# A change to a kernel

A Trainium2 kernel in Tile for eight cores. Each change is traced through the code before it is run; then its result is given, and at the end why.

## The inputs

From the reference program:

~~~python
D_MODEL = 1024
BATCH = 1
SEQ = 512
DEPTH = 1
N_HEADS_ATTN = 8
HEAD_DIM = 64
V_DIM = 2 * HEAD_DIM
QK_WIDTH = N_HEADS_ATTN * 2 * HEAD_DIM
ATTN_WIDTH = N_HEADS_ATTN * V_DIM
Q_BLOCK = 128
N_BUCKETS = 32
MAX_DISTANCE = 128
CONV_WIDTH = D_MODEL
CONV_K = 3
IN_SPLITS = (QK_WIDTH, 2 * QK_WIDTH, 2 * QK_WIDTH + ATTN_WIDTH,
             2 * QK_WIDTH + ATTN_WIDTH + CONV_WIDTH,
             2 * QK_WIDTH + ATTN_WIDTH + 2 * CONV_WIDTH,
             2 * QK_WIDTH + ATTN_WIDTH + 3 * CONV_WIDTH,
             2 * QK_WIDTH + ATTN_WIDTH + 3 * CONV_WIDTH + D_MODEL)
IN_COLS = 2 * QK_WIDTH + ATTN_WIDTH + 3 * CONV_WIDTH + 2 * D_MODEL
N_GROUPS = 4
EXPERTS_PER_GROUP = 8
N_EXPERTS = N_GROUPS * EXPERTS_PER_GROUP
TOP_K_IN_GROUP = 2
D_EXPERT = 512
EXPERT_BLOCK = 128
LN_EPS = 1e-5
DN_ALPHA = (2 * DEPTH) ** 0.25
DN_BETA = (8 * DEPTH) ** -0.25
kernel_name = "hybrid_diffattn_shortconv_hmoe_deepnorm"
_drawn_inputs = setup_float32
def setup_float32(seed: int = 0) -> dict:
    key = jax.random.key(0)
    ks = jax.random.split(key, 24)
    def nrm(k, shape, scale):
        return jax.random.normal(k, shape, jnp.float32) * scale
    L, D = DEPTH, D_MODEL
    return {
        "x": nrm(ks[0], (BATCH, SEQ, D), 1.0),
        "ln0_g": 1.0 + nrm(ks[1], (D,), 0.02),
        "ln0_b": nrm(ks[2], (D,), 0.02),
        "rel_table": nrm(ks[3], (N_BUCKETS, N_HEADS_ATTN), 0.5),
        "w_in": nrm(ks[4], (L, D, IN_COLS), D ** -0.5),
        "gate_b": nrm(ks[5], (L, 2, D), 0.1),
        "lam_vecs": nrm(ks[6], (L, 4, HEAD_DIM), 0.1),
        "subln_g": 1.0 + nrm(ks[7], (L, V_DIM), 0.02),
        "w_attn_proj": nrm(ks[8], (L, ATTN_WIDTH, D), ATTN_WIDTH ** -0.5),
        "conv_w": nrm(ks[9], (L, CONV_K, CONV_WIDTH), CONV_K ** -0.5),
        "w_conv_proj": nrm(ks[10], (L, CONV_WIDTH, D), CONV_WIDTH ** -0.5),
        "w_out": nrm(ks[11], (L, D, D), D ** -0.5 * DN_BETA),
        "ln1_g": 1.0 + nrm(ks[12], (L, D), 0.02),
        "ln1_b": nrm(ks[13], (L, D), 0.02),
        "w_rg": nrm(ks[14], (L, D, N_GROUPS), D ** -0.5),
        "b_rg": nrm(ks[15], (L, N_GROUPS), 0.01),
        "w_re": nrm(ks[16], (L, D, N_EXPERTS), D ** -0.5),
        "b_re": nrm(ks[17], (L, N_EXPERTS), 0.01),
        "w1": nrm(ks[18], (L, N_EXPERTS, D, D_EXPERT), D ** -0.5),
        "w3": nrm(ks[19], (L, N_EXPERTS, D, D_EXPERT), D ** -0.5),
        "w2": nrm(ks[20], (L, N_EXPERTS, D_EXPERT, D), D_EXPERT ** -0.5 * DN_BETA),
        "ln2_g": 1.0 + nrm(ks[21], (L, D), 0.02),
        "ln2_b": nrm(ks[22], (L, D), 0.02),
    }
def setup_float32(seed=0):
    import zlib
    import numpy as np
    out = dict(_drawn_inputs(seed))
    spreads = {}
    factors = {'gate_b': 3.258,
     'subln_g': 8.0,
     'b_rg': 192.974,
     'b_re': 21.298,
     'ln2_g': 20.432,
     'ln2_b': 21.196}
    for name, (base, spread) in spreads.items():
        noise = np.random.default_rng([zlib.crc32(name.encode()), seed]).standard_normal(out[name].shape)
        drawn = base * np.exp(spread * noise) if base else spread * noise
        out[name] = __import__('jax').numpy.asarray(drawn.astype(out[name].dtype))
    for name, factor in factors.items():
        out[name] = (out[name] * factor).astype(out[name].dtype)
    return out
def setup_inputs():
    return {k: jnp.asarray(v).astype(jnp.bfloat16) for k, v in setup_float32(0).items()}
~~~

## The kernel

This version passes the check below. Parts that the changes do not touch are left out, as marked.

~~~python
import numpy as np
import ml_dtypes
import concourse.bass as bass
from concourse import mybir
BF = mybir.dt.bfloat16
F32 = mybir.dt.float32
ALU = mybir.AluOpType
AF = mybir.ActivationFunctionType
AX = mybir.AxisListType
ALPHA = 2.0 ** 0.25
EPS = 1e-5
GROUPS = [list(range(8))]
def input_shard_spec():
    return {"rel_table": (None, ("core_a", "core_b", "hbm")), "x": (None, ("core_a", "core_b", "hbm"), None)}
def _bucket_onehot():
    oh = np.zeros((33, 640), np.float32)
    for u in range(640):
        rel = 511 - u
        if rel < 0:
            oh[32, u] = 1.0
            continue
        if rel < 16:
            b = rel
        else:
            v = np.float32(np.log(np.float32(rel) / np.float32(16))) / np.float32(np.log(8.0)) * np.float32(16)
            b = min(16 + int(v), 31)
        oh[b, u] = 1.0
    return oh
def _constants():
    cb = np.zeros((128, 512), np.float32)
    cb[:, 0:128] = np.eye(128)
    cb[:, 128:256] = np.eye(128)[::-1]
    cb[:, 256:384] = np.triu(np.ones((128, 128)), 1)
    cb[:, 384:512] = 1.0
    cf = np.zeros((128, 128 * 3 + 16), np.float32)
    cf[:, 0:128] = np.eye(128)
    i = np.arange(128)
    cf[:, 128:256] = (i[:, None] + 64) % 128 == i[None, :]
    cf[:, 256:384] = ALPHA * np.eye(128)
    cf[:, 384:400] = np.tile(np.arange(4) * 128.0 + 1.0, 4)[None, :]
    return cb.astype(ml_dtypes.bfloat16), cf
def kernel(tc, ins, outs):
    nc = tc.nc
# ... lines 44 to 56 left out
    vec_d = nc.dram_tensor("k_vec", [1, 640], BF)
    with tc.sbuf_pool(name="w", bufs=1) as wp, tc.sbuf_pool(name="s", bufs=1) as sp, \
            tc.sbuf_pool(name="r", bufs=3) as rp, tc.psum_pool(name="ps", bufs=1) as pp, \
            tc.manual_schedule(engines={mybir.EngineType.PE, mybir.EngineType.Activation, mybir.EngineType.DVE, mybir.EngineType.Pool}):
        PTAGS = [("S", 3), ("pj", 2), ("S", 3), ("pj", 2), ("S", 3), ("o", 1)]
        pctr = [0]
        def ps_tag(tag, bufs, shape=(128, 512), dt=F32):
            return pp.tile(list(shape), dt, name="p" + tag, tag=tag, bufs=bufs)
        def mm_ps():
            tag, n = PTAGS[pctr[0] % 6]
            pctr[0] += 1
            return ps_tag(tag, n)
        def s_ps():
            return ps_tag("S", 3)
        def pj_ps():
            return ps_tag("pj", 2)
        def tp_ps(shape, dt=BF):
            return pp.tile(list(shape), dt, name="tp", tag="tp", bufs=2)
        bulk = []
        def bulk_dma(out, in_, depth=2):
            d = nc.sync.dma_start(out=out, in_=in_)
            if len(bulk) >= depth:
                tc.add_manual_dep(d.ins, bulk[-depth].ins.name, mybir.DependencyInfo(mybir.DependencyClass.Sync, mybir.DependencyReason.DATA), reason="bulk throttle")
            bulk.append(d)
            return d
        mhalf = sp.tile([128, 1], F32, name="mhalf")
        nc.gpsimd.memset(mhalf[:], -0.5)
        x64 = sp.tile([64, 1024], BF, name="x64", tag="B8")
        nc.sync.dma_start(out=x64[:], in_=x[0, :, :])
        rowsA = sp.tile([16, 128], BF, name="rowsA")
        for k, nm in enumerate(["ln0_g", "ln0_b"]):
            nc.scalar.dma_start(out=rowsA[k * 8:(k + 1) * 8, :], in_=ins[nm][:].rearrange("(c p) -> c p", p=128))
        cb = sp.tile([128, 512], BF, name="cb")
        nc.scalar.dma_start(out=cb[:], in_=cb_d[:, :])
        ident = cb[:, 0:128]
        jrev = cb[:, 128:256]
        tri = cb[:, 256:384]
        ones = cb[:, 384:512]
        tab = sp.tile([33, 1], BF, name="tab")
        nc.vector.memset(tab[32:33, :], -1e30)
        nc.scalar.dma_start(out=tab[0:32, :], in_=ins["rel_table"][:, :])
        oh = sp.tile([33, 640], BF, name="oh", tag="oh")
        nc.scalar.dma_start(out=oh[:], in_=oh_d[:, :])
        rows = sp.tile([64, 128], BF, name="rows")
        nc.vector.memset(rows[:], 0.0)
        warm = sp.tile([128, 1], F32, name="warm")
        nc.scalar.activation(out=warm[:], in_=mhalf[:], func=AF.Exp)
        win = wp.tile([128, 8, 8, 128], BF, name="win", tag="win")
        def win_dma(sidx, depth=3):
            return bulk_dma(win[:, sidx, :, :],
                            w_in[0, :, bass.ds(pid * 128 + sidx * 1024, 128)].rearrange("(c p) n -> p c n", p=128), depth=depth)
        for sidx in (1, 0, 2):
            win_dma(sidx)
        xo = sp.tile([128, 512], BF, name="xo")
        for h in range(2):
            nc.sync.dma_start(out=xo[h * 64:(h + 1) * 64, :], in_=x[0, :, h * 512:(h + 1) * 512])
        cf = sp.tile([128, 400], F32, name="cf")
        nc.gpsimd.dma_start(out=cf[:], in_=cf_d[:, :])
        vrows = sp.tile([4, 512], BF, name="vrows")
# ... lines 116 to 118 left out
        vsel = sp.tile([8, 4, 128], BF, name="vsel")
        nc.gpsimd.dma_start(out=vsel[:], in_=vs_d[:, :, :])
        lamv = sp.tile([128, 4, 64], BF, name="lamv")
        nc.gpsimd.dma_start(out=lamv[:], in_=ins["lam_vecs"][0, :, :].partition_broadcast(128))
        def rsqrt(dst, var, eps):
            n = var.shape[0]
            tmp = rp.tile([128, 1], F32, name="rs_tmp")
            nc.vector.tensor_scalar(out=tmp[:n], in0=var, scalar1=eps, scalar2=None, op0=ALU.add)
            return nc.gpsimd.tensor_tensor(out=dst, in0=tmp[:n], in1=mhalf[:n], op=ALU.pow)
        wrb = sp.tile([128, 8, 36], BF, name="wrb")
        brow = sp.tile([1, 36], BF, name="brow")
        vrows2 = sp.tile([8, 512], BF, name="vrows2")
        def warm_pe(n):
            ps = pj_ps()
            for _ in range(n):
                nc.tensor.matmul(ps[:], lhsT=ident, rhs=cb[:], start=True, stop=True)
        st0 = sp.tile([64, 2, 6], F32, name="st0")
        for h in range(2):
            nc.vector.bn_stats(out=st0[:, h, :], in_=x64[:, h * 512:(h + 1) * 512])
        mv0 = sp.tile([64, 2], F32, name="mv0")
        nc.vector.bn_aggr(out=mv0[:], in_=st0[:])
        rs00 = sp.tile([64, 1], F32, name="rs00")
        pow0 = rsqrt(rs00[:], mv0[:, 1:2], EPS)
        parA = sp.tile([128, 16], F32, name="parA")
        prowA = tp_ps([128, 16])
        nc.tensor.transpose(prowA[:], rowsA[:], ident[:16, :16])
        nc.scalar.copy(out=parA[:], in_=prowA[:])
        n64 = sp.tile([64, 1024], BF, name="n64", tag="C8")
        hown = sp.tile([128, 8, 64], BF, name="hown")
        hT = sp.tile([128, 8, 512], BF, name="hT", tag="A8")
        with tc.collective(replica_groups=GROUPS, shared_outs=[hT[:]], sems=2) as cc:
# ... lines 150 to 152 left out
            for h in range(2):
                tpn = tp_ps([128, 4, 64])
                for k in range(4):
                    nc.tensor.transpose(tpn[:, k, :], n64[:, (h * 4 + k) * 128:(h * 4 + k + 1) * 128], ident[:64, :64])
                for k in range(4):
                    c = h * 4 + k
                    if h == 0:
                        nc.scalar.activation(out=hown[:, c, :], in_=tpn[:, k, :], func=AF.Identity, scale=parA[:, c:c + 1], bias=parA[:, 8 + c:9 + c])
                    else:
                        lastev = nc.vector.tensor_scalar(out=hown[:, c, :], in0=tpn[:, k, :], scalar1=parA[:, c:c + 1], scalar2=parA[:, 8 + c:9 + c], op0=ALU.mult, op1=ALU.add)
                incs.append(cc.remote_dma_broadcast_einops(hT[:, h * 4:(h + 1) * 4, :].rearrange("p c (r t) -> p c r t", r=8), hown[:, h * 4:(h + 1) * 4, :], remote_sem=cc.sems[h], repeat="R p c t -> S p c R t"))
            vps = s_ps()
            vps2 = s_ps()
            nc.tensor.matmul(vps[0:1, :], lhsT=tab[:, :], rhs=oh[:, 0:512], start=True, stop=True)
            nc.tensor.matmul(vps2[0:1, 0:128], lhsT=tab[:, :], rhs=oh[:, 512:640], start=True, stop=True)
            vec = sp.tile([1, 640], BF, name="vec")
            nc.vector.tensor_copy(vec[:, 0:512], vps[0:1, :])
            vcp = nc.vector.tensor_copy(vec[:, 512:640], vps2[0:1, 0:128])
            nc.gpsimd.dma_start(out=vec_d[:, :], in_=vec[:])
            for k, nm in enumerate(["ln1_g", "ln1_b"]):
                nc.gpsimd.dma_start(out=rows[16 + k * 8:24 + k * 8, :], in_=ins[nm][0, :].rearrange("(c p) -> c p", p=128))
            nc.gpsimd.dma_start(out=rows[32:33, :], in_=ins["subln_g"][0:1, :])
            hank = sp.tile([128, 512], BF, name="hank")
# ... lines 176 to 187 left out
        for i, sidx in enumerate((4, 5, 3, 6, 7)):
            d = win_dma(sidx)
            if i == 0:
                tc.add_manual_dep(d.ins, vcp.ins.name, mybir.DependencyInfo(mybir.DependencyClass.Sync, mybir.DependencyReason.DATA), reason="bulk after gather")
        identf = cf[:, 0:128]
        swap = cf[:, 128:256]
        alphai = cf[:, 256:384]
        gofs = cf[:, 384:400]
        iota1t = sp.tile([128, 512], F32, name="iota1t")
        iota1 = iota1t[:]
        def big(nm, key, tag):
            t = wp.tile([128, 8, 1024], BF, name=nm, tag=tag)
            for k in range(4):
                bulk_dma(t[:, 2 * k:2 * k + 2, :], ins[key][0, k * 256:(k + 1) * 256, :].rearrange("(c p) n -> p c n", p=128))
            return t
        wcp = big("wcp", "w_conv_proj", "wcp")
        wap = big("wap", "w_attn_proj", "wap")
        wot = big("wot", "w_out", "wot")
        w13 = []
        w2s = []
        for e in range(4):
            a = wp.tile([128, 2, 8, 512], BF, name=f"w13_{e}", tag=("w13a", "w13b", "wap", "win")[e])
            if e % 2 == 0:
                w2t = wp.tile([128, 2, 4, 1024], BF, name=f"w2_{e}", tag=("w2a", "wcp")[e // 2])
            b = w2t[:, e % 2, :, :]
            for k in range(2):
                for q in range(2):
                    bulk_dma(a[:, k, 4 * q:4 * q + 4, :], ins["w1" if k == 0 else "w3"][0, bass.ds(pid + e * 8, 1), q * 512:(q + 1) * 512, :].rearrange("e (c p) n -> p (e c) n", p=128))
            for q in range(2):
                bulk_dma(b[:, 2 * q:2 * q + 2, :], ins["w2"][0, bass.ds(pid + e * 8, 1), q * 256:(q + 1) * 256, :].rearrange("e (c p) n -> p (e c) n", p=128))
            w13.append(a)
            w2s.append(b)
        def vec_ps(k, alloc=None):
            ps = (alloc or mm_ps)()
            if k < 2:
                nc.tensor.matmul(ps[:], lhsT=vsel[0:4, k, :], rhs=vrows[:], start=True, stop=True)
            else:
                nc.tensor.matmul(ps[:], lhsT=vsel[0:8, k - 2, :], rhs=vrows2[:], start=True, stop=True)
            return ps
        def proj(sidx):
            ps = pj_ps()
            for c in range(8):
                nc.tensor.matmul(ps[:], lhsT=win[:, sidx, c, :], rhs=hT[:, c, :], start=(c == 0), stop=(c == 7))
            return ps
        snd1 = sp.tile([128, 8, 3, 64], BF, name="snd1", tag="G4")
        snd2 = sp.tile([128, 8, 64], BF, name="snd2")
        rcv1 = sp.tile([128, 8, 3, 64], BF, name="rcv1", tag="P4")
        rcv2 = sp.tile([128, 8, 64], BF, name="rcv2")
        qT = sp.tile([128, 512], BF, name="qT")
        kT = sp.tile([128, 512], BF, name="kT")
        v = sp.tile([128, 4, 128], BF, name="v")
        A = {}
        def at_scores(i):
            n = (i + 1) * 128
            es, lsum = [], []
            for hh in range(2):
                sps = s_ps()
                nc.tensor.matmul(sps[:, :n], lhsT=jrev, rhs=hank[:, (3 - i) * 128:512], start=True, stop=False)
                nc.tensor.matmul(sps[:, :n], lhsT=qT[hh * 64:(hh + 1) * 64, i * 128:(i + 1) * 128], rhs=kT[hh * 64:(hh + 1) * 64, :n], start=False, stop=True)
                nm = rp.tile([128, 1], F32, name=f"nm{hh}")
                nc.vector.tensor_reduce(out=nm[:], in_=sps[:, :n], axis=AX.X, op=ALU.max, negate=True)
                e = rp.tile([128, 512], BF, name=f"e{hh}", bufs=2)
                l = rp.tile([128, 1], F32, name=f"l{hh}")
# ... lines 251 to 254 left out
        def at_mix(i):
            n = (i + 1) * 128
            es, lsum = A[i]
            r2 = rp.tile([128, 1], F32, name="r2")
            nc.vector.reciprocal(r2[:], lsum[1][:])
            co = rp.tile([128, 1], F32, name="co")
            nc.vector.scalar_tensor_tensor(out=co[:], in0=lsum[0][:], scalar=nlam[:], in1=r2[:], op0=ALU.mult, op1=ALU.mult)
            a = rp.tile([128, 512], BF, name="a", bufs=2)
            nc.vector.scalar_tensor_tensor(out=a[:, :n], in0=es[1][:, :n], scalar=co[:], in1=es[0][:, :n], op0=ALU.mult, op1=ALU.add)
            l2e = rp.tile([128, 1], F32, name="l2e")
            nc.vector.tensor_scalar(out=l2e[:], in0=lsum[0][:], scalar1=lsum[0][:], scalar2=EPS, op0=ALU.mult, op1=ALU.mult)
            A[i] = (a, l2e)
        def at_tr(i):
            n = (i + 1) * 128
            a, l2e = A[i]
            tp = tp_ps([128, 512])
            for j in range(i + 1):
                nc.tensor.transpose(tp[:, j * 128:(j + 1) * 128], a[:, j * 128:(j + 1) * 128], ident)
            aT = rp.tile([128, 512], BF, name="aT", bufs=2)
            nc.scalar.copy(out=aT[:, :n], in_=tp[:, :n])
            A[i] = (aT, l2e)
        def at_av(i):
# ... lines 277 to 280 left out
            sq = rp.tile([128, 128], F32, name="sq")
            ss = rp.tile([128, 1], F32, name="ss")
            nc.scalar.activation(out=sq[:], in_=ops[:, :128], func=AF.Square, accum_out=ss[:])
            ms = rp.tile([128, 1], F32, name="ms")
            nc.vector.scalar_tensor_tensor(out=ms[:], in0=ss[:], scalar=1.0 / 128, in1=l2e[:], op0=ALU.mult, op1=ALU.add)
            rr = rp.tile([128, 1], F32, name="rr")
            nc.gpsimd.tensor_tensor(out=rr[:], in0=ms[:], in1=mhalf[:], op=ALU.pow)
            A[i] = (ops, rr)
        def at_on(i):
            ops, rr = A[i]
            on = rp.tile([128, 128], BF, name="on")
            nc.scalar.activation(out=on[:], in_=ops[:, :128], func=AF.Copy, scale=rr[:])
            A[i] = on
        def at_out(i):
            tpo = tp_ps([128, 128])
            nc.tensor.transpose(tpo[:], A[i][:], ident)
            nc.vector.tensor_scalar(out=snd2[:, 2 * i:2 * i + 2, :], in0=tpo[:].rearrange("p (s t) -> p s t", s=2), scalar1=sg8[:], scalar2=None, op0=ALU.mult)
        def ln_stats(srcs, name):
            m = len(srcs)
            st = rp.tile([128, 2, m, 6], F32, name=name + "st")
# ... lines 301 to 305 left out
            mv = sp.tile([128, 2], F32, name=name + "mv")
            nc.vector.bn_aggr(out=mv[:], in_=st[:].rearrange("p a m s -> p (a m) s"))
            rs = sp.tile([128, 1], F32, name=name + "rs")
            rsqrt(rs[:], mv[:, 1:2], EPS)
            return mv, rs
        lp = sp.tile([128, 2, 64], F32, name="lp")
        lv = lamv[:].rearrange("p (a b) d -> p a b d", b=2)
        nc.vector.tensor_tensor(out=lp[:], in0=lv[:, :, 0, :], in1=lv[:, :, 1, :], op=ALU.mult)
        ls = sp.tile([128, 2], F32, name="ls")
        nc.vector.tensor_reduce(out=ls[:], in_=lp[:], axis=AX.X, op=ALU.add)
        le = sp.tile([128, 2], F32, name="le")
        nc.scalar.activation(out=le[:], in_=ls[:], func=AF.Exp)
        nlam = sp.tile([128, 1], F32, name="nlam")
        nc.vector.tensor_tensor(out=nlam[:], in0=le[:, 1:2], in1=le[:, 0:1], op=ALU.subtract)
        nc.vector.tensor_scalar(out=nlam[:], in0=nlam[:], scalar1=-0.2, scalar2=None, op0=ALU.add)
        st2 = sp.tile([64, 2], F32, name="st2")
# ... lines 322 to 328 left out
        st2b = sp.tile([128, 2], F32, name="st2b")
        nc.vector.tensor_copy(st2b[:], rps[:, 0:2])
        res0 = sp.tile([128, 512], F32, name="res0")
# ... lines 332 to 338 left out
        par = sp.tile([128, 64], F32, name="par")
        nc.vector.tensor_copy(par[:], prow[:])
        g1c, b1c = (par[:, k * 8:(k + 1) * 8] for k in range(2, 4))
        sg8 = sp.tile([128, 1], F32, name="sg8")
        nc.vector.tensor_scalar(out=sg8[:], in0=par[:, 32:33], scalar1=0.8, scalar2=None, op0=ALU.mult)
        hgb = sp.tile([128, 2], F32, name="hgb")
        nc.vector.tensor_scalar(out=hgb[:], in0=par[:, 33:35], scalar1=0.5, scalar2=None, op0=ALU.mult)
        cw = par[:, 35:38]
        nc.gpsimd.iota(iota1, pattern=[[1, 512]], base=1, channel_multiplier=0, allow_small_or_imprecise_dtypes=True)
# ... lines 348 to 351 left out
        def gate(k):
            psg = proj(6 + k)
            th = rp.tile([128, 512], F32, name="th", tag="th", bufs=2)
            nc.scalar.activation(out=th[:], in_=psg[:], func=AF.Tanh, scale=0.5, bias=hgb[:, k:k + 1])
            nc.vector.tensor_scalar(out=snd1[:, :, k, :], in0=th[:].rearrange("p (s t) -> p s t", s=8), scalar1=0.5, scalar2=0.5, op0=ALU.mult, op1=ALU.add)
# ... lines 357 to 364 left out
        ccs = sp.tile([128, 512], F32, name="ccs", tag="F1")
        nc.scalar.copy(out=ccs[:], in_=pscc[:])
        at_mix(2)
        b1f = sp.tile([128, 2, 8, 64], BF, name="b1f", tag="P4")
        nc.gpsimd.tensor_copy(b1f[:, 0, :, :], b1c[:].unsqueeze(2).to_broadcast([128, 8, 64]))
        nc.gpsimd.tensor_copy(b1f[:, 1, :, :], g1c[:].unsqueeze(2).to_broadcast([128, 8, 64]))
        wrg = sp.tile([128, 8, 36], F32, name="wrg", tag="oh")
# ... lines 372 to 375 left out
        u = sp.tile([128, 514], F32, name="u", tag="F4")
# ... lines 377 to 382 left out
        for c in range(8):
            nc.tensor.matmul(cps[:64, 0:36], lhsT=b1f[:, 0, c, :], rhs=wrb[:, c, :], start=(c == 0), stop=False)
        nc.tensor.matmul(cps[:64, 0:36], lhsT=ones[0:1, 0:64], rhs=brow[:], start=False, stop=True)
        for c in range(8):
            nc.tensor.matmul(cps[:64, 64:100], lhsT=b1f[:, 1, c, :], rhs=wrb[:, c, :], start=(c == 0), stop=(c == 7))
        rconst = sp.tile([64, 36], F32, name="rconst")
        nc.vector.tensor_copy(rconst[:], cps[:64, 0:36])
        ncs = sp.tile([64, 36], F32, name="ncs")
        nc.vector.tensor_scalar(out=ncs[:], in0=cps[:64, 64:100], scalar1=-1.0, scalar2=None, op0=ALU.mult)
        at_on(3)
        at_scores(0)
        pscb = proj(3)
        t1 = sp.tile([128, 512], F32, name="t1", tag="F2")
        nc.scalar.activation(out=t1[:], in_=u[:, 2:514], func=AF.Copy, scale=cw[:, 2:3])
        at_mix(0)
        at_av(2)
# ... lines 399 to 401 left out
        t2 = sp.tile([128, 512], F32, name="t2", tag="F3")
        nc.vector.scalar_tensor_tensor(out=t2[:], in0=u[:, 1:513], scalar=cw[:, 1:2], in1=t1[:], op0=ALU.mult, op1=ALU.add)
        t3 = sp.tile([128, 512], F32, name="t3", tag="F1")
        nc.vector.scalar_tensor_tensor(out=t3[:], in0=u[:, 0:512], scalar=cw[:, 0:1], in1=t2[:], op0=ALU.mult, op1=ALU.add)
        nc.vector.tensor_tensor(out=snd1[:, :, 2, :], in0=t3[:].rearrange("p (s t) -> p s t", s=8), in1=pscb[:].rearrange("p (s t) -> p s t", s=8), op=ALU.mult)
        gate(0)
# ... lines 408 to 411 left out
        gate(1)
        with tc.collective(replica_groups=GROUPS, shared_outs=[rcv1[:], rcv2[:]], sems=2) as cc:
            s1, s2 = cc.sems
            at_out(1)
# ... lines 416 to 421 left out
            cc.wait_inc(s2, i2, acquire=[rcv2[:]])
        psy = mm_ps()
        for j in range(8):
            for r in range(8):
                nc.tensor.matmul(psy[:, j * 64:(j + 1) * 64], lhsT=wcp[:, r, j * 128:(j + 1) * 128], rhs=rcv1[:, r, 2, :], start=(r == 0), stop=(r == 7))
        ym = rp.tile([128, 8, 64], F32, name="ym", tag="th", bufs=2)
        nc.vector.tensor_tensor(out=ym[:], in0=psy[:].rearrange("p (j t) -> p j t", j=8), in1=rcv1[:, :, 1, :], op=ALU.mult)
        om = rp.tile([128, 8, 64], F32, name="om", tag="slu", bufs=2)
        mT = sp.tile([128, 8, 64], BF, name="mT")
        for q in range(2):
            pso = mm_ps()
            for j in range(4):
                for r in range(8):
                    nc.tensor.matmul(pso[:, j * 64:(j + 1) * 64], lhsT=wap[:, r, (4 * q + j) * 128:(4 * q + j + 1) * 128], rhs=rcv2[:, r, :], start=(r == 0), stop=(r == 7))
            nc.vector.tensor_tensor(out=om[:, 4 * q:4 * q + 4, :], in0=pso[:, 0:256].rearrange("p (j t) -> p j t", j=4), in1=rcv1[:, 4 * q:4 * q + 4, 0, :], op=ALU.mult)
            nc.vector.tensor_tensor(out=mT[:, 4 * q:4 * q + 4, :], in0=om[:, 4 * q:4 * q + 4, :], in1=ym[:, 4 * q:4 * q + 4, :], op=ALU.add)
        psm = mm_ps()
        for r in range(8):
            for h in range(2):
                nc.tensor.matmul(psm[h * 64:(h + 1) * 64, :], lhsT=mT[:, r, :], rhs=wot[:, r, h * 512:(h + 1) * 512], start=(r == 0), stop=(r == 7))
        tln = sp.tile([128, 512], F32, name="tln", tag="F1")
        nc.vector.tensor_tensor(out=tln[:], in0=psm[:], in1=res0[:], op=ALU.add)
        tpf = mm_ps()
        for c in range(4):
            nc.tensor.transpose(tpf[:, c * 128:(c + 1) * 128], tln[:, c * 128:(c + 1) * 128], identf)
        n1T = sp.tile([128, 4, 2, 64], F32, name="n1T", tag="F2")
        nc.scalar.copy(out=n1T[:], in_=tpf[:].rearrange("p (c h t) -> p c h t", c=4, h=2))
        mm1, rs1 = ln_stats([tln[:]], "l1")
        lgp = mm_ps()
        for k in range(8):
            h, c = k // 4, k % 4
            nc.tensor.matmul(lgp[:64, 0:36], lhsT=n1T[:, c, h, :], rhs=wrg[:, k, :], start=(k == 0), stop=(k == 7))
        n1b = sp.tile([128, 512], BF, name="n1b")
        nc.vector.tensor_scalar(out=n1b[:], in0=tln[:], scalar1=mm1[:, 0:1], scalar2=rs1[:], op0=ALU.subtract, op1=ALU.mult)
        H = sp.tile([128, 4, 1024], BF, name="H", tag="A8")
        Wl = sp.tile([128, 4, 4], F32, name="Wl")
        wsd = sp.tile([64, 8, 4], F32, name="wsd")
        with tc.collective(replica_groups=GROUPS, shared_outs=[H[:], Wl[:]], sems=2) as cc:
# ... lines 460 to 463 left out
            lg = sp.tile([64, 36], F32, name="lg")
            nc.vector.scalar_tensor_tensor(out=lg[:], in0=ncs[:], scalar=mm1[:64, 0:1], in1=lgp[:64, 0:36], op0=ALU.mult, op1=ALU.add)
            nc.vector.scalar_tensor_tensor(out=lg[:], in0=lg[:], scalar=rs1[:64], in1=rconst[:], op0=ALU.mult, op1=ALU.add)
            ngm = sp.tile([64, 1], F32, name="ngm")
            nc.vector.tensor_reduce(out=ngm[:], in_=lg[:, 0:4], axis=AX.X, op=ALU.max, negate=True)
            eg = sp.tile([64, 4], F32, name="eg")
            gsum = sp.tile([64, 1], F32, name="gsum")
            nc.scalar.activation(out=eg[:], in_=lg[:, 0:4], func=AF.Exp, bias=ngm[:], accum_out=gsum[:])
            pen = sp.tile([64, 4], F32, name="pen")
            nc.vector.tensor_scalar(out=pen[:], in0=lg[:, 0:4], scalar1=ngm[:], scalar2=0.0, op0=ALU.add, op1=ALU.is_lt)
            em = sp.tile([64, 4, 8], F32, name="em")
            nc.vector.scalar_tensor_tensor(out=em[:], in0=pen[:].unsqueeze(2).to_broadcast([64, 4, 8]), scalar=-1e30, in1=lg[:, 4:36].rearrange("p (g s) -> p g s", g=4), op0=ALU.mult, op1=ALU.add)
            m8 = sp.tile([64, 8], F32, name="m8")
            nc.vector.max(out=m8[:], in_=em[:].rearrange("p g s -> p (g s)"))
            nm1 = sp.tile([64, 1], F32, name="nm1")
            nc.vector.tensor_scalar(out=nm1[:], in0=m8[:, 0:1], scalar1=-1.0, scalar2=None, op0=ALU.mult)
            ee = sp.tile([64, 4, 8], F32, name="ee")
            nc.scalar.activation(out=ee[:], in_=em[:], func=AF.Exp, bias=nm1[:])
            wu = sp.tile([64, 4, 8], F32, name="wu")
            ssum = sp.tile([64, 1], F32, name="ssum")
            nc.vector.scalar_tensor_tensor(out=wu[:], in0=em[:], scalar=m8[:, 1:2], in1=ee[:], op0=ALU.is_ge, op1=ALU.mult, accum_out=ssum[:])
            pr = sp.tile([64, 1], F32, name="pr")
            nc.vector.tensor_tensor(out=pr[:], in0=gsum[:], in1=ssum[:], op=ALU.mult)
            nc.vector.reciprocal(pr[:], pr[:])
            nc.vector.tensor_scalar(out=wsd[:], in0=wu[:].rearrange("p g s -> p s g"), scalar1=pr[:], scalar2=None, op0=ALU.mult)
            warm_pe(12)
            i2 = cc.remote_dma_broadcast_einops(Wl[:], wsd[:], remote_sem=s2, rearrange="R (a b) S c -> S (R a) b c", sizes={"a": 16, "b": 4})
            cc.wait_inc(s2, i2, acquire=[Wl[:]])
            cc.wait_inc(s1, i1, acquire=[H[:]])
        I = sp.tile([128, 28], BF, name="I")
        nc.gpsimd.memset(I[:, 0:12], 0.0)
        nc.vector.tensor_scalar(out=I[:, 12:28], in0=Wl[:].rearrange("p b g -> p (b g)"), scalar1=0.0, scalar2=None, op0=ALU.is_gt)
        pos = mm_ps()
        I2 = I[:, 12:28]
        nc.tensor.matmul(pos[:, 0:16], lhsT=tri, rhs=I2, start=True, stop=False)
        for s in range(1, 4):
            nc.tensor.matmul(pos[:, 0:16], lhsT=ones, rhs=I[:, 12 - 4 * s:28 - 4 * s], start=False, stop=(s == 3))
        sl = sp.tile([128, 16], F32, name="sl")
        nc.vector.tensor_tensor(out=sl[:], in0=pos[:, 0:16], in1=gofs, op=ALU.add)
        nc.vector.tensor_tensor(out=sl[:], in0=sl[:], in1=I2, op=ALU.mult)
        slot = sp.tile([128, 4], F32, name="slot")
        nc.vector.tensor_reduce(out=slot[:], in_=sl[:].rearrange("p (b g) -> p b g", g=4), axis=AX.X, op=ALU.add)
        wsum = sp.tile([128, 4], F32, name="wsum")
        nc.vector.tensor_reduce(out=wsum[:], in_=Wl[:], axis=AX.X, op=ALU.add)
        wsb = sp.tile([128, 4], BF, name="wsb")
        nc.vector.tensor_copy(wsb[:], wsum[:])
        P = sp.tile([128, 4, 512], BF, name="P", tag="P4")
        for b in range(4):
            nc.vector.tensor_scalar(out=P[:, b, :], in0=iota1, scalar1=slot[:, b:b + 1], scalar2=None, op0=ALU.is_equal)
        XT = sp.tile([128, 8, 512], BF, name="XT", tag="B8")
        for c in range(8):
            ps = mm_ps()
            for b in range(4):
                nc.tensor.matmul(ps[:], lhsT=H[:, b, c * 128:(c + 1) * 128], rhs=P[:, b, :], start=(b == 0), stop=(b == 3))
            if c % 2 == 0:
                nc.scalar.activation(out=XT[:, c, :], in_=ps[:], func=AF.Identity, scale=g1c[:, c:c + 1], bias=b1c[:, c:c + 1])
            else:
                nc.vector.tensor_scalar(out=XT[:, c, :], in0=ps[:], scalar1=g1c[:, c:c + 1], scalar2=b1c[:, c:c + 1], op0=ALU.mult, op1=ALU.add)
        gps = mm_ps()
        for e in range(4):
            for b in range(4):
                nc.tensor.matmul(gps[:, e:e + 1], lhsT=P[:, b, e * 128:(e + 1) * 128], rhs=wsb[:, b:b + 1], start=(b == 0), stop=(b == 3))
        gs = sp.tile([128, 4], F32, name="gs")
        nc.vector.tensor_copy(gs[:], gps[:, 0:4])
        GT = sp.tile([128, 4, 512], BF, name="GT", tag="G4")
        for e in range(4):
            tp = tp_ps([128, 512])
            for b in range(4):
                nc.tensor.transpose(tp[:, b * 128:(b + 1) * 128], P[:, b, e * 128:(e + 1) * 128], ident)
            nc.vector.tensor_copy(GT[:, e, :], tp[:])
        res1 = sp.tile([128, 512], F32, name="res1")
        nc.vector.scalar_tensor_tensor(out=res1[:], in0=tln[:], scalar=mm1[:, 0:1], in1=vec_ps(2)[:], op0=ALU.subtract, op1=ALU.mult)
        nc.vector.scalar_tensor_tensor(out=res1[:], in0=res1[:], scalar=rs1[:], in1=vec_ps(3)[:], op0=ALU.mult, op1=ALU.add)
        g2s = sp.tile([128, 512], F32, name="g2s", tag="F3")
        nc.scalar.copy(out=g2s[:], in_=vec_ps(4)[:])
        b2s = sp.tile([128, 512], F32, name="b2s", tag="F2")
        nc.scalar.copy(out=b2s[:], in_=vec_ps(5)[:])
        Y = sp.tile([128, 4, 1024], BF, name="Y", tag="C8")
        hids = []
        def up(e):
            p1 = mm_ps()
            p3 = mm_ps()
            for j in range(4):
                for c in range(8):
                    nc.tensor.matmul(p1[:, j * 128:(j + 1) * 128], lhsT=w13[e][:, 0, c, j * 128:(j + 1) * 128], rhs=XT[:, c, e * 128:(e + 1) * 128], start=(c == 0), stop=(c == 7))
            for j in range(4):
                for c in range(8):
                    nc.tensor.matmul(p3[:, j * 128:(j + 1) * 128], lhsT=w13[e][:, 1, c, j * 128:(j + 1) * 128], rhs=XT[:, c, e * 128:(e + 1) * 128], start=(c == 0), stop=(c == 7))
            th = rp.tile([128, 512], F32, name="th", tag="th", bufs=2)
            nc.scalar.activation(out=th[:], in_=p1[:], func=AF.Tanh, scale=0.5)
            sl_ = rp.tile([128, 512], F32, name="slu", tag="slu", bufs=2)
            nc.vector.scalar_tensor_tensor(out=sl_[:], in0=th[:], scalar=1.0, in1=p1[:], op0=ALU.add, op1=ALU.mult)
            hid = rp.tile([128, 512], BF, name="hid", bufs=2)
            nc.vector.scalar_tensor_tensor(out=hid[:], in0=sl_[:], scalar=0.5, in1=p3[:], op0=ALU.mult, op1=ALU.mult)
            hids.append(hid)
        def down(e):
            hid = hids[e]
            for h in range(2):
                py = mm_ps()
                for j in range(4):
                    nc.tensor.matmul(py[:], lhsT=hid[:, j * 128:(j + 1) * 128], rhs=w2s[e][:, j, h * 512:(h + 1) * 512], start=(j == 0), stop=(j == 3))
                if h == 0:
                    nc.scalar.mul(Y[:, e, h * 512:(h + 1) * 512], py[:], gs[:, e:e + 1])
                else:
                    nc.vector.tensor_scalar(out=Y[:, e, h * 512:(h + 1) * 512], in0=py[:], scalar1=gs[:, e:e + 1], scalar2=None, op0=ALU.mult)
        part = wp.tile([128, 2, 4, 512], BF, name="part", tag="wot")
        snd3 = sp.tile([128, 2, 4, 512], BF, name="snd3", tag="A8")
        rcv3 = sp.tile([128, 8, 512], BF, name="rcv3", tag="B8")
        up(0)
        up(1)
        down(0)
        up(2)
        down(1)
        down(2)
        for h in range(2):
            for b in range(4):
                ps = mm_ps()
                for e in range(3):
                    nc.tensor.matmul(ps[:], lhsT=GT[:, e, b * 128:(b + 1) * 128], rhs=Y[:, e, h * 512:(h + 1) * 512], start=(e == 0), stop=(e == 2))
                if b % 2 == 0:
                    nc.scalar.copy(out=part[:, h, b, :], in_=ps[:])
                else:
                    nc.vector.tensor_copy(part[:, h, b, :], ps[:])
        up(3)
        down(3)
        with tc.collective(replica_groups=GROUPS, shared_outs=[rcv3[:]], sems=2) as cc:
            incs = [0, 0]
            for k in range(2):
                cols = slice(k * 256, (k + 1) * 256)
                for h in range(2):
                    for q in range(2):
                        ps = mm_ps()
                        for b in range(2):
                            o = ps[:, b * 256:(b + 1) * 256]
                            nc.tensor.matmul(o, lhsT=ident, rhs=part[:, h, 2 * q + b, cols], start=True, stop=False)
                            nc.tensor.matmul(o, lhsT=GT[:, 3, (2 * q + b) * 128:(2 * q + b + 1) * 128], rhs=Y[:, 3, h * 512 + k * 256:h * 512 + (k + 1) * 256], start=False, stop=True)
                        src = ps[:].rearrange("p (b c) -> p b c", b=2)
                        if q == 0:
                            nc.scalar.copy(out=snd3[:, h, 0:2, cols], in_=src)
                        else:
                            nc.vector.tensor_copy(snd3[:, h, 2:4, cols], src)
                    incs[k] += cc.remote_dma_broadcast_einops(rcv3[h * 64:(h + 1) * 64, :, cols], snd3[:, h, :, cols], remote_sem=cc.sems[k], rearrange="R (S a) b c -> S (a b) R c", sizes={"a": 16, "b": 4})
            psf = [mm_ps() for k in range(2)]
            for k in range(2):
                nc.tensor.matmul(psf[k][:, 0:256], lhsT=alphai, rhs=res1[:, k * 256:(k + 1) * 256], start=True, stop=False)
            for k in range(2):
                cols = slice(k * 256, (k + 1) * 256)
                cc.wait_inc(cc.sems[k], incs[k], acquire=[rcv3[:, :, cols]])
                for r in range(8):
                    nc.tensor.matmul(psf[k][:, 0:256], lhsT=ident, rhs=rcv3[:, r, cols], start=False, stop=(r == 7))
        mm2, rs2 = ln_stats([psf[0][:, 0:256], psf[1][:, 0:256]], "l2")
        t2n = sp.tile([128, 512], F32, name="t2n", tag="F4")
        fo = sp.tile([128, 512], BF, name="fo")
        fin = sp.tile([128, 8, 512], BF, name="fin", tag="C8")
        for k in range(2):
            cols = slice(k * 256, (k + 1) * 256)
            nc.vector.scalar_tensor_tensor(out=t2n[:, cols], in0=psf[k][:, 0:256], scalar=mm2[:, 0:1], in1=g2s[:, cols], op0=ALU.subtract, op1=ALU.mult)
        with tc.collective(replica_groups=GROUPS, shared_outs=[fin[:]], sems=2) as cc:
            incs = []
            for k in range(2):
                cols = slice(k * 256, (k + 1) * 256)
                nc.vector.scalar_tensor_tensor(out=fo[:, cols], in0=t2n[:, cols], scalar=rs2[:], in1=b2s[:, cols], op0=ALU.mult, op1=ALU.add)
                incs.append(cc.remote_dma_broadcast_einops(fin[:, :, cols], fo[:, cols], remote_sem=cc.sems[k], repeat="R p c -> S p R c"))
            for k in range(2):
                cols = slice(k * 256, (k + 1) * 256)
                cc.wait_inc(cc.sems[k], incs[k], acquire=[fin[:, :, cols]])
        for k in range(2):
            for h in range(2):
                eng = nc.sync if h == 0 else nc.scalar
                eng.dma_start(out=out[0, :, h * 512 + k * 256:h * 512 + (k + 1) * 256].rearrange("(r t) c -> t r c", r=8), in_=fin[h * 64:(h + 1) * 64, :, k * 256:(k + 1) * 256])
~~~

## The check

Each version is built for the chip and then run in the instruction-level simulator with its race detector on. The run must end, and the outputs must be finite and agree with the reference within bounds. A version can fail by a data race, a semaphore race, a deadlock, NaN or inf, wrong values, a read of memory that it has not written, or a refusal by the build. The simulator fills memory that was never written with NaN and refuses most reads of bytes that still belong to an earlier tile. Tile gives a tile its slot at its first write; tiles of one tag take their slots in the order in which the code first writes them, while other ready work may be reordered; a deadlock over slots is found when the kernel is built.

## Change 1, to the kernel above

~~~diff
--- before.py
+++ after.py
@@ -4,6 +4,7 @@
 from concourse import mybir
 BF = mybir.dt.bfloat16
 F32 = mybir.dt.float32
+I32 = mybir.dt.int32
 ALU = mybir.AluOpType
 AF = mybir.ActivationFunctionType
 AX = mybir.AxisListType
@@ -62,12 +63,13 @@
         pctr = [0]
         def ps_tag(tag, bufs, shape=(128, 512), dt=F32):
             return pp.tile(list(shape), dt, name="p" + tag, tag=tag, bufs=bufs)
+        banks = []
         def mm_ps():
-            tag, n = PTAGS[pctr[0] % 6]
+            i = pctr[0] % 6
             pctr[0] += 1
-            return ps_tag(tag, n)
+            return banks[i] if banks else ps_tag(*PTAGS[i])
         def s_ps():
-            return ps_tag("S", 3)
+            return mm_ps() if banks else ps_tag("S", 3)
         def pj_ps():
             return ps_tag("pj", 2)
         def tp_ps(shape, dt=BF):
@@ -129,9 +131,8 @@
         brow = sp.tile([1, 36], BF, name="brow")
         vrows2 = sp.tile([8, 512], BF, name="vrows2")
         def warm_pe(n):
-            ps = pj_ps()
             for _ in range(n):
-                nc.tensor.matmul(ps[:], lhsT=ident, rhs=cb[:], start=True, stop=True)
+                nc.tensor.matmul(mm_ps()[:], lhsT=ident, rhs=cb[:], start=True, stop=True)
         st0 = sp.tile([64, 2, 6], F32, name="st0")
         for h in range(2):
             nc.vector.bn_stats(out=st0[:, h, :], in_=x64[:, h * 512:(h + 1) * 512])
@@ -486,6 +487,8 @@
             nc.vector.tensor_tensor(out=pr[:], in0=gsum[:], in1=ssum[:], op=ALU.mult)
             nc.vector.reciprocal(pr[:], pr[:])
             nc.vector.tensor_scalar(out=wsd[:], in0=wu[:].rearrange("p g s -> p s g"), scalar1=pr[:], scalar2=None, op0=ALU.mult)
+            pctr[0] = 0
+            banks.extend([mm_ps() for _ in range(6)])
             warm_pe(12)
             i2 = cc.remote_dma_broadcast_einops(Wl[:], wsd[:], remote_sem=s2, rearrange="R (a b) S c -> S (R a) b c", sizes={"a": 16, "b": 4})
             cc.wait_inc(s2, i2, acquire=[Wl[:]])
@@ -498,39 +501,73 @@
         nc.tensor.matmul(pos[:, 0:16], lhsT=tri, rhs=I2, start=True, stop=False)
         for s in range(1, 4):
             nc.tensor.matmul(pos[:, 0:16], lhsT=ones, rhs=I[:, 12 - 4 * s:28 - 4 * s], start=False, stop=(s == 3))
-        sl = sp.tile([128, 16], F32, name="sl")
-        nc.vector.tensor_tensor(out=sl[:], in0=pos[:, 0:16], in1=gofs, op=ALU.add)
-        nc.vector.tensor_tensor(out=sl[:], in0=sl[:], in1=I2, op=ALU.mult)
+        cnt = mm_ps()
+        for b in range(4):
+            nc.tensor.matmul(cnt[:, 0:4], lhsT=ones, rhs=I[:, 12 + 4 * b:16 + 4 * b], start=(b == 0), stop=(b == 3))
+        cnti = sp.tile([128, 4], I32, name="cnti")
+        nc.vector.tensor_scalar(out=cnti[:], in0=cnt[:, 0:4], scalar1=1.0, scalar2=128.0, op0=ALU.max, op1=ALU.min)
+        cmax = sp.tile([128, 1], F32, name="cmax")
+        over = sp.tile([128, 1], I32, name="over")
+        P = sp.tile([128, 4, 512], BF, name="P", tag="P4")
+        XT = sp.tile([128, 8, 512], BF, name="XT", tag="B8")
+        GT = sp.tile([128, 4, 512], BF, name="GT", tag="G4")
+        gs = sp.tile([128, 4], F32, name="gs")
+        q = sp.tile([128, 16], F32, name="q")
+        va = sp.tile([128, 16], F32, name="va")
         slot = sp.tile([128, 4], F32, name="slot")
-        nc.vector.tensor_reduce(out=slot[:], in_=sl[:].rearrange("p (b g) -> p b g", g=4), axis=AX.X, op=ALU.add)
         wsum = sp.tile([128, 4], F32, name="wsum")
+        wsb = sp.tile([128, 4], BF, name="wsb")
+        shp = [nc.tensor.shape_register(e) for e in range(4)]
+        def slots(o):
+            if o == 0:
+                nc.vector.scalar_tensor_tensor(out=va[:], in0=pos[:, 0:16], scalar=128.0, in1=I2, op0=ALU.is_lt, op1=ALU.mult)
+                nc.vector.tensor_copy(q[:], pos[:, 0:16])
+            else:
+                nc.vector.tensor_scalar(out=q[:], in0=q[:], scalar1=-128.0, scalar2=None, op0=ALU.add)
+                nc.vector.scalar_tensor_tensor(out=va[:], in0=q[:], scalar=0.0, in1=I2, op0=ALU.is_ge, op1=ALU.mult)
+                nc.vector.scalar_tensor_tensor(out=va[:], in0=q[:], scalar=128.0, in1=va[:], op0=ALU.is_lt, op1=ALU.mult)
+            sl = rp.tile([128, 16], F32, name="sl")
+            nc.vector.tensor_tensor(out=sl[:], in0=q[:], in1=gofs, op=ALU.add)
+            nc.vector.tensor_tensor(out=sl[:], in0=sl[:], in1=va[:], op=ALU.mult)
+            nc.vector.tensor_reduce(out=slot[:], in_=sl[:].rearrange("p (b g) -> p b g", g=4), axis=AX.X, op=ALU.add)
+            for b in range(4):
+                nc.vector.tensor_scalar(out=P[:, b, :], in0=iota1, scalar1=slot[:, b:b + 1], scalar2=None, op0=ALU.is_equal)
+        def gather(dyn):
+            for c in range(8):
+                ps = mm_ps()
+                if dyn:
+                    for e in range(4):
+                        for b in range(4):
+                            nc.tensor.matmul(ps[:, e * 128:(e + 1) * 128].shape_from_register(shp[e]), lhsT=H[:, b, c * 128:(c + 1) * 128],
+                                             rhs=P[:, b, e * 128:(e + 1) * 128].shape_from_register(shp[e]), start=(b == 0), stop=(b == 3))
+                else:
+                    for b in range(4):
+                        nc.tensor.matmul(ps[:], lhsT=H[:, b, c * 128:(c + 1) * 128], rhs=P[:, b, :], start=(b == 0), stop=(b == 3))
+                if c % 2 == 0:
+                    nc.scalar.activation(out=XT[:, c, :], in_=ps[:], func=AF.Identity, scale=g1c[:, c:c + 1], bias=b1c[:, c:c + 1])
+                else:
+                    nc.vector.tensor_scalar(out=XT[:, c, :], in0=ps[:], scalar1=g1c[:, c:c + 1], scalar2=b1c[:, c:c + 1], op0=ALU.mult, op1=ALU.add)
+        def gates_and_transposes():
+            gps = mm_ps()
+            for e in range(4):
+                for b in range(4):
+                    nc.tensor.matmul(gps[:, e:e + 1], lhsT=P[:, b, e * 128:(e + 1) * 128], rhs=wsb[:, b:b + 1], start=(b == 0), stop=(b == 3))
+            nc.vector.tensor_copy(gs[:], gps[:, 0:4])
+            for e in range(4):
+                tp = tp_ps([128, 512])
+                for b in range(4):
+                    nc.tensor.transpose(tp[:, b * 128:(b + 1) * 128], P[:, b, e * 128:(e + 1) * 128], ident)
+                nc.vector.tensor_copy(GT[:, e, :], tp[:])
+        slots(0)
+        for e in range(4):
+            ne = nc.values_load(cnti[0:1, e:e + 1], engines=[mybir.EngineType.PE], min_val=1, max_val=128, skip_runtime_bounds_check_because="clamped to 1..128 by the tensor_scalar that wrote it")
+            nc.tensor.move_shape([shp[e]], [[(1, ne)]])
         nc.vector.tensor_reduce(out=wsum[:], in_=Wl[:], axis=AX.X, op=ALU.add)
-        wsb = sp.tile([128, 4], BF, name="wsb")
         nc.vector.tensor_copy(wsb[:], wsum[:])
-        P = sp.tile([128, 4, 512], BF, name="P", tag="P4")
-        for b in range(4):
-            nc.vector.tensor_scalar(out=P[:, b, :], in0=iota1, scalar1=slot[:, b:b + 1], scalar2=None, op0=ALU.is_equal)
-        XT = sp.tile([128, 8, 512], BF, name="XT", tag="B8")
-        for c in range(8):
-            ps = mm_ps()
-            for b in range(4):
-                nc.tensor.matmul(ps[:], lhsT=H[:, b, c * 128:(c + 1) * 128], rhs=P[:, b, :], start=(b == 0), stop=(b == 3))
-            if c % 2 == 0:
-                nc.scalar.activation(out=XT[:, c, :], in_=ps[:], func=AF.Identity, scale=g1c[:, c:c + 1], bias=b1c[:, c:c + 1])
-            else:
-                nc.vector.tensor_scalar(out=XT[:, c, :], in0=ps[:], scalar1=g1c[:, c:c + 1], scalar2=b1c[:, c:c + 1], op0=ALU.mult, op1=ALU.add)
-        gps = mm_ps()
-        for e in range(4):
-            for b in range(4):
-                nc.tensor.matmul(gps[:, e:e + 1], lhsT=P[:, b, e * 128:(e + 1) * 128], rhs=wsb[:, b:b + 1], start=(b == 0), stop=(b == 3))
-        gs = sp.tile([128, 4], F32, name="gs")
-        nc.vector.tensor_copy(gs[:], gps[:, 0:4])
-        GT = sp.tile([128, 4, 512], BF, name="GT", tag="G4")
-        for e in range(4):
-            tp = tp_ps([128, 512])
-            for b in range(4):
-                nc.tensor.transpose(tp[:, b * 128:(b + 1) * 128], P[:, b, e * 128:(e + 1) * 128], ident)
-            nc.vector.tensor_copy(GT[:, e, :], tp[:])
+        nc.vector.tensor_reduce(out=cmax[:], in_=cnt[:, 0:4], axis=AX.X, op=ALU.max)
+        nc.vector.tensor_scalar(out=over[:], in0=cmax[:], scalar1=128.0, scalar2=None, op0=ALU.is_gt)
+        gather(True)
+        gates_and_transposes()
         res1 = sp.tile([128, 512], F32, name="res1")
         nc.vector.scalar_tensor_tensor(out=res1[:], in0=tln[:], scalar=mm1[:, 0:1], in1=vec_ps(2)[:], op0=ALU.subtract, op1=ALU.mult)
         nc.vector.scalar_tensor_tensor(out=res1[:], in0=res1[:], scalar=rs1[:], in1=vec_ps(3)[:], op0=ALU.mult, op1=ALU.add)
@@ -539,23 +576,24 @@
         b2s = sp.tile([128, 512], F32, name="b2s", tag="F2")
         nc.scalar.copy(out=b2s[:], in_=vec_ps(5)[:])
         Y = sp.tile([128, 4, 1024], BF, name="Y", tag="C8")
-        hids = []
-        def up(e):
+        hids = {}
+        def up(e, dyn=True):
             p1 = mm_ps()
             p3 = mm_ps()
-            for j in range(4):
-                for c in range(8):
-                    nc.tensor.matmul(p1[:, j * 128:(j + 1) * 128], lhsT=w13[e][:, 0, c, j * 128:(j + 1) * 128], rhs=XT[:, c, e * 128:(e + 1) * 128], start=(c == 0), stop=(c == 7))
-            for j in range(4):
-                for c in range(8):
-                    nc.tensor.matmul(p3[:, j * 128:(j + 1) * 128], lhsT=w13[e][:, 1, c, j * 128:(j + 1) * 128], rhs=XT[:, c, e * 128:(e + 1) * 128], start=(c == 0), stop=(c == 7))
+            for k, p in enumerate((p1, p3)):
+                for j in range(4):
+                    o = p[:, j * 128:(j + 1) * 128]
+                    for c in range(8):
+                        r = XT[:, c, e * 128:(e + 1) * 128]
+                        nc.tensor.matmul(o.shape_from_register(shp[e]) if dyn else o, lhsT=w13[e][:, k, c, j * 128:(j + 1) * 128],
+                                         rhs=r.shape_from_register(shp[e]) if dyn else r, start=(c == 0), stop=(c == 7))
             th = rp.tile([128, 512], F32, name="th", tag="th", bufs=2)
             nc.scalar.activation(out=th[:], in_=p1[:], func=AF.Tanh, scale=0.5)
             sl_ = rp.tile([128, 512], F32, name="slu", tag="slu", bufs=2)
             nc.vector.scalar_tensor_tensor(out=sl_[:], in0=th[:], scalar=1.0, in1=p1[:], op0=ALU.add, op1=ALU.mult)
             hid = rp.tile([128, 512], BF, name="hid", bufs=2)
             nc.vector.scalar_tensor_tensor(out=hid[:], in0=sl_[:], scalar=0.5, in1=p3[:], op0=ALU.mult, op1=ALU.mult)
-            hids.append(hid)
+            hids[e] = hid
         def down(e):
             hid = hids[e]
             for h in range(2):
@@ -586,6 +624,25 @@
                     nc.vector.tensor_copy(part[:, h, b, :], ps[:])
         up(3)
         down(3)
+        def scatter_add(es):
+            for h in range(2):
+                for b in range(4):
+                    ps = mm_ps()
+                    for i, e in enumerate(es):
+                        nc.tensor.matmul(ps[:], lhsT=GT[:, e, b * 128:(b + 1) * 128], rhs=Y[:, e, h * 512:(h + 1) * 512], start=(i == 0), stop=(i == len(es) - 1))
+                    nc.vector.tensor_tensor(out=part[:, h, b, :], in0=ps[:], in1=part[:, h, b, :], op=ALU.add)
+        ovr = nc.values_load(over[0:1, 0:1], engines=[mybir.EngineType.PE, mybir.EngineType.Activation, mybir.EngineType.DVE], min_val=0, max_val=1, skip_runtime_bounds_check_because="result of a comparison")
+        with tc.If(ovr > 0):
+            scatter_add([3])
+            for o in range(1, 4):
+                slots(o)
+                gather(False)
+                gates_and_transposes()
+                for e in range(4):
+                    up(e, False)
+                    down(e)
+                scatter_add(range(4))
+            nc.vector.memset(Y[:, 3, :], 0.0)
         with tc.collective(replica_groups=GROUPS, shared_outs=[rcv3[:]], sems=2) as cc:
             incs = [0, 0]
             for k in range(2):
~~~

### Trace

1. The hunks, in order.
   - `I32` is added.
   - `mm_ps` returns `banks[i]` once `banks` is filled, and `s_ps` follows it.
   - `warm_pe` takes a fresh `mm_ps()` per matmul.
   - After `wsd`, `pctr[0] = 0` and six tiles go into `banks` (tags S, pj, S, pj, S, o).
   - The routing block gains `cnt`, `cnti`, `over`, `q`, `va`, four shape registers, and the functions `slots`, `gather` and `gates_and_transposes`. Gather matmuls get a column count from a register.
   - `up` gets the same count, and `hids` becomes a dict.
   - After `down(3)` come `scatter_add` and a `tc.If(ovr > 0)` that runs overflow rounds.

2. PSUM capacity. Tags S 3, pj 2, o 1 and tp 2 make 8 banks, the Trainium skill's total. The six persistent tiles use the whole of S, pj and o. Does later code ask for those tags directly? After the extend, `pj_ps` is called only through `proj`, whose printed calls are earlier. `vec_ps(2..5)`, `up`, `down`, `psf`, `pos` and `gps` go through `mm_ps`. Transposes use tp. No later request competes for the six slots.

3. Slot acquisition. `warm_pe(12)` starts with `pctr` at 6, so it writes banks 0,1,2,3,4,5,0,...,5, ending at 18. First writes per tag follow code order. The preceding owners are `lgp`, `tpf`, `psm` and the like. `lgp` is last read by the first `lg` instruction, before the extend; `tpf` by `n1T`; `psm` by `tln`. All printed readers precede, so these waits point backwards.

4. Earlier `warm_pe` calls, if any, lie in left-out lines. There the rotation now moves S, pj and o instead of one pj tile. The printed consumers of `psy`, `pso`, `psm` and `tpf` follow their producers directly, and each only needs PE work already issued. The verdict cannot rest on unseen calls.

5. Partial writes. `ps[:, e * 128:(e + 1) * 128].shape_from_register(shp[e])` writes only ne columns, while `nc.scalar.activation(out=XT[:, c, :], in_=ps[:]...)` reads 512. Are the others ever unwritten? `warm_pe` multiplies `ident` by `cb[:]`, 512 columns by 128 partitions, in every bank. These are the same tiles, so no byte is unwritten or owned by an earlier tile. Starting values are entries of `cb`, 0 or 1.

6. Gather by hand. `pos` is bank 0 and `cnt` bank 1. Gather c=0 takes bank 2, c=3 bank 5, c=4 bank 0, c=5 bank 1, c=7 bank 3. With ne = 90 for e = 1, columns 128..217 are new and 218..255 old. Reuse of bank 0 follows the reads of `pos` in `slots(0)`; reuse of bank 1 follows `cnti` and `cmax`. Tile tracks these as write-after-read, and `q` keeps `pos` for later rounds.

7. Do stale columns reach an output? Column s of XT is slot s, then column s of `p1`, `p3` and `hid`, then row s of `py`. Slots at ne or above have no one in P, so `gs` is 0 there and Y is 0 times a finite number. GT's row is zero too. Stale values pass through `hid` as a product of two PSUM values; a few such steps from ordinary magnitudes do not reach the bf16 limit, which is of fp32 range. No 0 times inf is indicated.

8. Accumulation bits. For each e, the four b matmuls finish before the next e issues its start. The Trainium skill says that a start clears bits over the bank and leaves data, so clearing a finished group is harmless. Within one e every b uses the same ne, so each written column got the start. The same holds in `up` over c. `pos` and `cnt` are in different banks.

9. Counts. `cnt` sums `I[:, 12 + 4 * b:16 + 4 * b]` over four blocks and 128 partitions: tokens per group column, matching `gofs` entries g*128+1. It is clamped to 1..128 and written as int32. A group with no tokens has ne = 1, multiplying a zero P column. Valid slots run from 0 to min(count,128)-1, inside ne. `cnti` is written by VectorE before the PE load reads it, a tracked dependency.

10. `slots(0)`: `va = (pos < 128) * I2`, then `(q + gofs) * va`. Each token lies in one group, so the reduce over g leaves one slot, as with the previous formula where nothing overflowed. Operands: `pos` is the only PSUM input and `I2` is SBUF, within the skill's one-PSUM-tensor rule for VectorE. `q`, `va` and `slot` are written before use, and `wsb` before `gates_and_transposes`.

11. Name capture. `slots` closes over `q`, which the `rcv3` collective rebinds by `for q in range(2)`. That loop runs after the final `slots` call, and nothing between `slots(0)` and the If rebinds it. `down` finds `hids[e]` by key; e is stored by each `up`.

12. The If body uses PE, ACT and DVE only, and `ovr` is loaded on those three. Round o = 1: q drops by 128, valid is 0 ≤ q < 128, and P, XT, `gs`, GT and Y are rebuilt with full-width matmuls. `scatter_add([3])` first uses the old Y and GT; the final `memset(Y[:, 3, :], 0.0)` makes the later GT[3] term zero. With `slots(0)`, the three rounds cover 512 tokens. Not taken, Y[3] and GT stay as built and the sums match the old order.

13. Tags across the If. XT (B8) gives way to `rcv3`, H (A8) to `snd3`, Y (C8) to `fin`; each successor's first write is after the block. Does a peer write `rcv3` over XT early? The collective lists `shared_outs=[rcv3[:]]`, so the handover stays after the block's reads. `part` is written before `scatter_add` reads it. `th`, `slu`, `hid` and `tp` rotate with readers directly behind.

14. `psf` after the extend: eight `ps` uses, then two distinct banks, and the one call that follows, `s_ps` in `ln_stats`, takes the next bank after them, so neither accumulator is overwritten. SBUF growth is a few hundred bytes.

15. Weighing: the riskiest new access is the full-width read of banks written only to ne columns. It closes on the full-width `warm_pe(12)` over the same six tiles and on the zero `gs`. The residue is left-out `warm_pe` calls and acceptance of the register-shaped operands. The forecast is a pass.

Verdict before the run: it passes the check (chance of passing: 77 in 100).

### Result

The version passed the check.

## Why change 1 passed

A near version deadlocked:

~~~text
concourse.bass_interp.DeadlockException: Deadlock detected!
Tile rcv3_1169 (needed by I-3032, InstRemoteDMABroadcastHostgenTriggerAnt from kernel.py::643) is waiting for a slot of tag 'B8' of pool 's' (bufs=1); all of that tag's slots are held by XT_919.
Tile po_1053 (needed by I-1054, InstMatmult from kernel.py::538) is waiting for a slot of tag 'o' of pool 'ps' (bufs=1); all of that tag's slots are held by po_909.
If the tiles on a line above must be live at the same time, raise bufs= for their tag or give some of them another tag.
Core 0, ins I-1055, InstMatmult from kernel.py::538 deadlocked waiting for instruction I-1054, InstMatmult from kernel.py::538 to start in instruction I-1055
[cut]
~~~

From that version to this one:

~~~diff
--- before.py
+++ after.py
@@ -64,10 +64,11 @@
         def ps_tag(tag, bufs, shape=(128, 512), dt=F32):
             return pp.tile(list(shape), dt, name="p" + tag, tag=tag, bufs=bufs)
+        banks = []
         def mm_ps():
-            tag, n = PTAGS[pctr[0] % 6]
+            i = pctr[0] % 6
             pctr[0] += 1
-            return ps_tag(tag, n)
+            return banks[i] if banks else ps_tag(*PTAGS[i])
         def s_ps():
-            return ps_tag("S", 3)
+            return mm_ps() if banks else ps_tag("S", 3)
         def pj_ps():
             return ps_tag("pj", 2)
@@ -487,4 +488,6 @@
             nc.vector.reciprocal(pr[:], pr[:])
             nc.vector.tensor_scalar(out=wsd[:], in0=wu[:].rearrange("p g s -> p s g"), scalar1=pr[:], scalar2=None, op0=ALU.mult)
+            pctr[0] = 0
+            banks.extend([mm_ps() for _ in range(6)])
             warm_pe(12)
             i2 = cc.remote_dma_broadcast_einops(Wl[:], wsd[:], remote_sem=s2, rearrange="R (a b) S c -> S (R a) b c", sizes={"a": 16, "b": 4})
@@ -562,8 +565,8 @@
         nc.vector.tensor_reduce(out=wsum[:], in_=Wl[:], axis=AX.X, op=ALU.add)
         nc.vector.tensor_copy(wsb[:], wsum[:])
+        nc.vector.tensor_reduce(out=cmax[:], in_=cnt[:, 0:4], axis=AX.X, op=ALU.max)
+        nc.vector.tensor_scalar(out=over[:], in0=cmax[:], scalar1=128.0, scalar2=None, op0=ALU.is_gt)
         gather(True)
         gates_and_transposes()
-        nc.vector.tensor_reduce(out=cmax[:], in_=cnt[:, 0:4], axis=AX.X, op=ALU.max)
-        nc.vector.tensor_scalar(out=over[:], in0=cmax[:], scalar1=128.0, scalar2=None, op0=ALU.is_gt)
         res1 = sp.tile([128, 512], F32, name="res1")
         nc.vector.scalar_tensor_tensor(out=res1[:], in0=tln[:], scalar=mm1[:, 0:1], in1=vec_ps(2)[:], op0=ALU.subtract, op1=ALU.mult)
~~~

The delicate tile is `cnt`. The near version read it for `cmax` and `over` after `gather(True)` and `gates_and_transposes()`, while each `mm_ps()` took a rotating slot.

The ids place it: counting back from `XT_919` through P, over, cmax, the `tensor_scalar`, cnti and four matmuls gives 909, so `po_909` is `cnt`. Six tiles later in `PTAGS` a gather tile, `po_1053` (c = 5), asks for the single `o` slot. PE stops there. Under `manual_schedule` DVE keeps code order, so it needs that tile for the odd evacuation before it reaches `cmax`, the last reader of `cnt`. `rcv3` waiting on XT is downstream. The deciding rule, from the message and the code: a slot is freed only after its tile's last reader, and that reader stood behind the waiter.

This version has the reader before `gather(True)`. It also fixes six tiles in `banks`, so gather asks for no new slot. `cnt` is bank 1 and c = 5 writes bank 1, now after `cmax`. With `banks` but the late `cmax`, the code order would read gather's columns as counts (not run). `warm_pe(12)` fills all six banks at full width, so columns past `ne` are old but written.

On a chip. No chip run of this version is shown, and a pass in the simulator leaves that open.

The trace in hindsight. The forecast was right. Step 6 decided it: bank 1 is rewritten by gather c = 5 only after `cnti` and `cmax`, and the `cmax` read is the one the near version had too late (`cnti` was already early there). Recounted: `pctr` goes 6 to 18, `pos` is bank 0, `cnt` bank 1, c = 7 bank 3. Steps 5 and 7 rightly close the columns past `ne`. Step 4 rested on left-out calls, and step 13's handover was asserted from `shared_outs`; the simulator pass settles both for the check. It does not show whether the If arm of step 12 ran.

To carry over. When a result in a rotating PSUM tile gains a second reader, count the allocations between its write and that reader: if the rotation returns to its tag first, no other slot of that tag can come free (here `o` has only one) and the reader's engine is in order behind the new tile's evacuation, the build deadlocks. If the rotation is replaced by fixed tiles, check the same distance for an overwrite.
